# A change to a kernel

A Trainium2 kernel in raw Bass. Each change is traced through the code before it is run; then its result is given, and at the end why.

## The inputs

From the reference program:

~~~python
D_MODEL = 2048
BATCH = 1
SEQ = 256
DEPTH = 2
DEC_BATCH = 8
DEC_SEQ = 1
PAST_LEN = 256
PAGE_SIZE = 128
HS = 64
D_A = D_MODEL // 2
H_A = D_A // HS
R_W = 64
R_A = 64
R_V = 32
GN_EPS = 64e-5
HD = 64
D_B = D_MODEL // 2
H_B = D_B // HD
G_KV = 4
R_Q = H_B // G_KV
KV_W = G_KV * HD
CMP_LEN = 32
CMP_STRIDE = 16
CMP_HID = 128
SEL_LEN = 64
N_TOP = 16
WIN = 512
Q_BLOCK = 32
NUM_BUCKETS = 32
MAX_DIST = 128
SCALE = HD ** -0.5
A_COLS = 4 * D_A + R_W + R_A
B_COLS = 2 * D_B + 6 * KV_W + 3 * H_B
IN_COLS = A_COLS + B_COLS + 2 * D_MODEL
ALPHA = (2 * DEPTH) ** 0.25
BETA = (8 * DEPTH) ** -0.25
LN_EPS = 1e-5
NEG = -1e30
kernel_name = 'hybrid_rwkv7_nsa_decoder_step'
~~~

The reference program's inputs, by name, type and shape:

~~~text
x_prompt: float32 [1, 256, 2048]
x_sample: float32 [8, 1, 2048]
cache_kv: float32 [2, 20, 128, 4, 4, 64]
cache_win_kv: float32 [2, 8, 256, 2, 4, 64]
state_wkv: float32 [2, 8, 16, 64, 64]
state_shift: float32 [2, 8, 4224]
page_table: int32 [8, 2]
w_in: float32 [2, 2048, 11952]
mu_shift: float32 [2, 4224]
rw_w0: float32 [2, 1024]
rw_w2: float32 [2, 64, 1024]
rw_a0: float32 [2, 1024]
rw_a2: float32 [2, 64, 1024]
rw_kk: float32 [2, 1024]
rw_ka: float32 [2, 1024]
rw_rk: float32 [2, 16, 64]
rw_gn_g: float32 [2, 1024]
rw_gn_b: float32 [2, 1024]
rw_v0: float32 [1, 1024]
rw_v1: float32 [1, 1024, 32]
rw_v2: float32 [1, 32, 1024]
cmp_w1: float32 [2, 2, 2048, 128]
cmp_b1: float32 [2, 2, 128]
cmp_w2: float32 [2, 2, 128, 64]
cmp_b2: float32 [2, 2, 64]
rel_bias: float32 [32, 16]
w_up_a: float32 [2, 1024, 2048]
w_up_b: float32 [2, 1024, 2048]
w_out: float32 [2, 2048, 2048]
ln_g: float32 [2, 2048]
ln_b: float32 [2, 2048]
~~~

## The kernel

This version passes the check below. Parts that the changes do not touch are left out, as marked.

~~~python
import math
from contextlib import ExitStack
import numpy as np
import concourse.bass as bass
from concourse import mybir
F32 = mybir.dt.float32
I32 = mybir.dt.int32
ALU = mybir.AluOpType
ACT = mybir.ActivationFunctionType
AX = mybir.AxisListType
P = 128
D = 2048
KT = D // P
SEQ, NB = 256, 8
T = SEQ + NB
DEPTH = 2
HD = 64
NG, NH = 4, 16
R0, K0, V0, LO, Z0 = 0, 8, 16, 24, 25
Q0, KV0, GL, ZB0 = 33, 41, 53, 54
A_TILES = 33
# ... lines 22 to 29 left out
CMP_N = 2 * NSQ * 16
# ... lines 31 to 40 left out
MU, PW0, PA0, PKK, PKA, PRK, PGG, PGB, PV0 = 0, 33, 41, 49, 57, 65, 73, 81, 89
LNG, LNB, CB1, B2K = 97, 113, 129, 131
N_PAR = 132
OM, W0H, A0H, V0H, KA1 = 0, 33, 41, 49, 57
N_DER = 66
EPS = 65
HEAD = 12
SPLIT = 12
# ... lines 49 to 52 left out
N_SMALL = 10
SCAN_C = SMALL_C + N_SMALL * C
SEL_W = 98 + P
# ... lines 56 to 65 stand in the diff
HALF = T // 2
BLK = KT // 2
QK = BLK // 2
# ... lines 69 to 71 left out
FIRST = {}
for number, (kind, _) in enumerate(TILES):
# ... lines 74 to 87 left out
BEHIND_MIX[f"o{UNITS - 1}"] = 12
BEHIND_MIX.update({"as0": 20, "as1": 44, "as2": 8, "as3": 6})
def plan():
# ... lines 91 to 101 stand in the diff
        for name, n in BEHIND_MIX.items():
            m = upto[L, name] = min(m + n, first + N_TILES * KT)
        upto[L, "gates"] = first + N_TILES * KT
    return upto
# ... lines 106 to 124 left out
    return np.concatenate([np.asarray(m, np.float32) for m in parts], 1)
class Steps:
    def __init__(self, sem, rounds):
        self.sem, self.value, self.passed, self.names = sem, {}, [0], []
        for it, names in enumerate(rounds):
# ... lines 130 to 134 left out
    def done(self, ins, it, name):
        assert self.names[self.k] == (it, name), ((it, name), self.names[self.k])
        self.k += 1
        ins.then_inc(self.sem, 1)
def hybrid_trunk(nc, ins, outs):
    (x_t, w_all, par, sht, lora, v2w, v1, b2v, toep, bs, states, c_cmp, c_sel, c_win, w1d, w2d, page_table, c_mats, pick) = ins
    (y_t, kv_t, win_old, wkv_prompt, shift_t, wkv_sample) = outs
    n_phys = c_cmp.shape[1]
    with ExitStack() as ctx:
        def sb(name, shape, dt=F32):
            return ctx.enter_context(nc.sbuf_tensor(name, shape, dt))
        def sem(name):
            return ctx.enter_context(nc.semaphore(name))
        XT = sb("XT", [P, KT, T])
        H = sb("H", [P, H_TILES, T])
# ... lines 150 to 152 left out
        TOEP = sb("TOEP", [P, NH, 2 * P])
        BS = sb("BS", [P, KEYS + NBLK])
        PT = sb("PT", [P, DEPTH, N_PAR])
        PD = sb("PD", [P, DEPTH, N_DER])
        SHT = sb("SHT", [P, DEPTH, A_TILES, NB])
        SHO = sb("SHO", [P, A_TILES, NB + 1])
# ... lines 159 to 163 left out
        KNVC = sb("KNVC", [P, NSQ * 4 * HD])
        KN = KNVC[:, 0:8 * T].rearrange("p (t n) -> p t n", n=T)
# ... lines 166 to 186 left out
        PB = ctx.enter_context(nc.psum_tensor("PB", [P, 8, 512], F32))
# ... lines 188 to 232 left out
        SS = [(take(P, 4, P), take(P, 4, 2 * P)) for _ in range(3)]
# ... lines 234 to 256 left out
        LMA, LDA, LDQ, LVA = (take(P, T) for _ in range(4))
        flat = lambda a: a[:, :, :].rearrange("p t n -> p (t n)")
        block_of = lambda a, at: a[:, at:at + BLK * P].rearrange("p (k n) -> p k n", n=P)
# ... lines 260 to 273 stand in the diff
        d_state = [sem("states_loaded0"), sem("states_loaded1")]
        d_pt, d_w2 = sem("page_table_loaded"), sem("cmp_out_loaded")
        d_x = [sem(f"x_loaded{q}") for q in range(4)]
        d_att = [sem("att_loaded0"), sem("att_loaded1")]
# ... lines 278 to 283 stand in the diff
        scaled = sem("tile_scaled")
        S = {}
        def steps(phase, rounds, **engines):
            for e, names in engines.items():
                S[phase + "_" + e] = Steps(sem(phase + "_" + e), [names(i) if callable(names) else names for i in range(rounds)])
# ... lines 289 to 291 left out
        steps("low", DEPTH, v=" ".join(f"kk{i}" for i in range(8)) + " max rs kn kn2", a=lambda L: " ".join(f"sq{i}" for i in range(8)) + " lo" + (" vv" if L else "") + " sqrt", t=lambda L: ("vv " if L else "") + "ss bc bc2")
# ... lines 293 to 297 left out
        steps("mix", DEPTH, a="half tanh gates pick", t="v0 v1 v2 v3 gates pick", v="gl gate")
# ... lines 299 to 301 left out
        steps("cm", DEPTH * 2, a="ctx th", t="h out", v="x0 x x2 x3 x4 g out")
        steps("cb", DEPTH, t="sc pt", v="zero add max sub sum rc cg ok ps", a="exp pt")
        steps("sc", DEPTH * UNITS, t="s0 s", v="add max", a="exp")
        steps("pv", DEPTH * UNITS, t="pt0 pt1 o", v="rc cg ps", a="pt0 pt1")
# ... lines 306 to 311 stand in the diff
        steps("xa", DEPTH, a="scale")
        steps("op", DEPTH * PAIRS, t="st1 st2 st3 st4p st4", v="a11 d1 a22 d2 a21 b22 d3")
        steps("os", DEPTH * BOTH, v="s2 s4", p="s1 s3")
        steps("ot", DEPTH, v="t1a t3a t2a t4a t1b t3b t2b t4b t1c t3c t2c t4c t1d t3d t2d t4d")
# ... lines 316 to 319 left out
        def step(key, it, name):
            return S[key].sem, S[key].value[it, name]
        def on(eng, key, it, name):
            eng.wait_ge(*step(key, it, name))
        def before(eng, key, it):
            if S[key].passed[it]:
                eng.wait_ge(S[key].sem, S[key].passed[it])
# ... lines 327 to 343 stand in the diff
            return VF[:, t - V0, :] if kind == "v" and L == 0 else H[:, t, :]
        block = ctx.enter_context(nc.Block())
        @block.sync
        def _(sp):
            def load_x(q):
# ... lines 349 to 355 stand in the diff
                    load_block(L, 1, b)
                for g in range(2, UPS + 2):
                    old = L * UPS + g - 2
                    sp.wait_ge(*step("up_t", old, "st1b"))
                    sp.wait_ge(*step("os_p", L * BOTH + g - 2, "s3"))
                    sp.wait_ge(*step("os_v", L * BOTH + g - 2, "s4"))
                    load_block(L, g, 0)
                    load_block(L, g, 1)
                    sp.wait_ge(*step("up_t", old, "p4a"))
                    load_block(L, g, 2)
                    sp.wait_ge(*step("up_t", old, "p4b"))
                    load_block(L, g, 3)
                sp.wait_ge(*step("os_p", L * BOTH + UPS, "s3"))
                load_block(L, UPS + 2, 2)
                for j in range(2, PAIRS):
                    old, sums = L * PAIRS + j - 2, L * BOTH + UPS + j - 2
                    sp.wait_ge(*step("op_t", old, "st1"))
                    sp.wait_ge(*step("os_p", sums, "s3"))
                    sp.wait_ge(*step("os_v", sums, "s2"))
                    load_block(L, UPS + j, 0)
                    sp.wait_ge(*step("os_v", sums, "s4"))
                    load_block(L, UPS + j, 1)
                    if j + 1 < PAIRS:
                        sp.wait_ge(*step("os_p", sums + 1, "s3"))
                        load_block(L, UPS + j + 1, 2)
                    sp.wait_ge(*step("op_t", old, "st4p"))
                    load_block(L, UPS + j, 3)
            load_x(0)
# ... lines 384 to 396 stand in the diff
                    if n == 0 and half == 0:
                        load_x(1)
# ... lines 399 to 404 stand in the diff
                    load_block(L, 0, (10, 11, 13, 14).index(i - FIRST["ga"]))
            load_pairs(DEPTH - 1)
            for i, j in stores:
                if j <= SPLIT:
                    sp.wait_ge(*step("ln_a", DEPTH - 1, f"aff{j - 1}"))
                else:
                    sp.wait_ge(*step("ln_v", DEPTH - 1, "affv"))
                sp.dma_start(y_t[:, i:j, :], XT[:, i:j, :]).then_inc(st_y, 16)
            sp.wait_ge(st_y, 16 * len(stores))
        @block.gpsimd
        def _(po):
            def dma(out, in_, s):
                po.dma_start(out, in_).then_inc(s, 16)
# ... lines 418 to 438 stand in the diff
                        dma(win_old[L, 2 * hq + w], c_win[L, 2 * hq + w], st_win)
                        dma(wkv_prompt[L, 2 * hq + w], ST[:, NCH % 2, w, :], st_wkv)
                all_projected(po, L, "q", 7)
                dma(shift_t[L], SHO[:, :, :], st_shift)
                dma(kv_t[L], H[:, KV0:KV0 + 12, :], st_kv)
                if L + 1 < DEPTH:
                    po.wait_ge(*step("rw_t", (L + 1) * NQUAD - 1, "low"))
# ... lines 446 to 460 left out
                for h, i in enumerate(halves):
                    po.wait_ge(*step("rs_v", L, f"s2{h}"))
# ... lines 463 to 483 left out
                for odd in range(2):
                    po.wait_ge(*step("as_t", L, f"sc{odd}"))
                    for m in range(NB // 2):
                        b = 2 * m + odd
                        for pg in range(2):
# ... lines 489 to 495 stand in the diff
                    half = lambda a, k: a[:, :, k * QK * P:(k + 1) * QK * P]
                    two = lambda a: a.rearrange("p (h k) n -> p h (k n)", h=2)
                    pair_loaded(po, L, g, 2)
                    pair_loaded(po, L, g, 3)
                    if g:
                        po.wait_ge(*step("up_t", L * UPS + g - 1, "st2b"))
                        po.wait_ge(*step("os_v", L * BOTH + g - 1, "s2"))
# ... lines 503 to 506 left out
                for j in range(PAIRS):
# ... lines 508 to 511 left out
                    if j:
                        po.wait_ge(*step("op_t", L * PAIRS + j - 1, "st2"))
                    else:
                        po.wait_ge(*step("up_t", (L + 1) * UPS - 1, "st2b"))
                    po.wait_ge(*step("os_v", L * BOTH + g - 1, "s2"))
# ... lines 517 to 526 left out
        def _(pe):
# ... lines 528 to 531 left out
            def project(*place):
                while at[0] < UPTO[place]:
                    n, k = divmod(at[0], KT)
                    L, i = divmod(n, N_TILES)
# ... lines 536 to 542 stand in the diff
                            pe.wait_ge(*step("op_v", L * PAIRS - 1, "d3"))
# ... lines 544 to 550 stand in the diff
                        else:
                            pe.wait_ge(*step("ln_v", L - 1, "affv"))
                    rows, bank, start, stop = slice(0, P), 6 + s, k == 0, k == KT - 1
                    x = XT[:, k, :]
                    if kind == "gl":
                        rows, start, stop = slice(k % 2 * C, k % 2 * C + C), k < 2, k >= KT - 2
                    ins = mm(PB[rows, bank, 0:T], WT[:, s, k, 0:rows.stop - rows.start], x, start=start, stop=stop)
# ... lines 558 to 563 stand in the diff
                w = PW[g % 2]
                first, second = ([PB[:, 4 * h + 2 * (g % 2) + i, :] for h in range(2)] for i in range(2))
                tiles = (Z0, ZB0)
# ... lines 567 to 574 left out
                pe.wait_ge(*step("os_p", sums, "s3"))
                for h in range(2):
                    if g == 0:
                        pe.wait_ge(*step("ut_v", L, "t4" + "ab"[h]))
# ... lines 579 to 584 left out
                pe.wait_ge(*step("os_v", sums, "s2"))
                for h in range(2):
                    pe.wait_ge(*step("up_v", it, "f11" + "ab"[h]))
# ... lines 588 to 590 left out
                for h in range(2):
                    d, c = second[h][:, t0], second[h][:, t1]
                    pair_loaded(pe, L, g, 2 + h)
                    pe.wait_ge(*step("up_v", it, "v" + "ab"[h]))
# ... lines 595 to 597 left out
                    pe.wait_ge(*step("os_v", sums, "s4"))
# ... lines 599 to 601 left out
            def out_pair(L, j, begin, end):
                it, g = L * PAIRS + j, UPS + j
                sums = L * BOTH + g
                t0, t1 = slice(0, HALF), slice(HALF, T)
                w = PW[g % 2]
                first, second = PB[:, 4 + j % 2 * 2, :], PB[:, 5 + j % 2 * 2, :]
                a, b, d, c = first[:, t0], first[:, t1], second[:, t0], second[:, t1]
                for unit in range(begin, end):
# ... lines 610 to 626 left out
                    elif product == 2:
                        if k == 0:
                            pe.wait_ge(*step("os_p", sums, "s3"))
# ... lines 630 to 633 left out
                    elif product == 4:
                        if k == 0:
                            pe.wait_ge(*step("os_v", sums, "s2"))
# ... lines 637 to 643 left out
                    else:
                        if k == 0:
                            pe.wait_ge(*step("os_v", sums, "s4"))
# ... lines 647 to 649 left out
            both = [slice(a * C, a * C + C) for a in range(2)]
            other = lambda ra: both[1 - ra.start // C]
            up, low = (lambda ra: slice(ra.start, ra.start + 32)), (lambda ra: slice(ra.start + 32, ra.stop))
            each = [(c, ra) for c in range(NCH) for ra in both]
# ... lines 654 to 663 stand in the diff
                for k in range(8):
                    pe.wait_ge(*step("low_a", L, f"sq{k}"))
                    rows, sel = to_row(k)
                    ins = mm(PB[rows, 0, 0:T], sel, SQ[:, k, :], start=k < 4, stop=k >= 4)
# ... lines 668 to 673 stand in the diff
                mark("low_t", L, ins, "bc")
                project(L, "bc")
                pe.wait_ge(*step("low_v", L, "kn"))
# ... lines 677 to 680 left out
                for hq in range(NQUAD):
# ... lines 682 to 686 left out
                    if hq == 0:
                        pe.wait_ge(d_lora, 16 * (L + 1))
                        pe.wait_ge(*step("low_v", L, "kn2"))
                        pe.wait_ge(*step("low_a", L, "lo"))
# ... lines 691 to 919 left out
                for u in range(UNITS):
# ... lines 921 to 927 left out
                    s0, s1 = SS[u % 3]
# ... lines 929 to 1012 left out
                pe.wait_ge(*step("ln_v", L, f"sum{HEAD - 1}"))
# ... lines 1014 to 1016 left out
                for k in range(HEAD):
                    pe.wait_ge(*step("ln_a", L, f"hq{k // 4}"))
# ... lines 1019 to 1022 left out
                pe.wait_ge(*step("ln_a", L, "hv"))
                mm(PB[:, 1, 0:T], cm(ONES), LVA[:, :], start=True, stop=False)
                pe.wait_ge(*step("ln_v", L, f"sum{KT - 3}"))
                mm(PB[:, 0, 0:T], cm(ONES), LSUM[:, :], start=True, stop=False)
                pe.wait_ge(*step("op_v", (L + 1) * PAIRS - 1, "d3"))
                mm(PB[:, 0, 0:T], cm(ONES), XT[:, KT - 2, :], start=False, stop=False)
                mark("ln_t", L, mm(PB[:, 0, 0:T], cm(ONES), XT[:, KT - 1, :], start=False, stop=True), "mu")
                for k in range(HEAD, KT):
                    pe.wait_ge(*step("ln_a", L, f"sq{(k - HEAD) // 2}"))
                    mm(PB[:, 1, 0:T], cm(ONES), LSQ[:, k, :], start=False, stop=False)
                pe.wait_ge(*step("ln_v", L, "e"))
                mark("ln_t", L, mm(PB[:, 1, 0:T], ident, LDQ[:, :], start=False, stop=True), "var")
        @block.scalar
        def _(sc):
            act = nc.scalar.activation
            at = [0]
# ... lines 1039 to 1045 stand in the diff
                    n = at[0]
                    L, i = divmod(n, N_TILES)
                    kind, t = TILES[i]
                    s, u = n % 2, n // 2
# ... lines 1050 to 1063 stand in the diff
                        copy(H[:, t, :], psum).then_inc(tile_out[s], 1)
                    else:
                        if kind == "gb" and t == 9:
                            sc.wait_ge(*step("mix_t", L, "v3"))
                            sc.wait_ge(st_kv, 16 * (L + 1))
                        if kind == "ga" and t == 0:
                            sc.wait_ge(*step("gn_v", L, "out"))
                        act(H[:, t if kind == "ga" else GB_AT[t], :], psum, ACT.Tanh, scale=0.5).then_inc(tile_out[s], 1)
            for L in range(DEPTH):
# ... lines 1073 to 1078 stand in the diff
                if L:
                    sc.wait_ge(*step("low_t", L, "vv"))
                    mark("low_a", L, copy(VV1[:, :], PB[:, 1, 0:T]), "vv")
                sc.wait_ge(*step("low_v", L, "max"))
# ... lines 1083 to 1085 left out
                for hq in range(NQUAD):
# ... lines 1087 to 1094 left out
                    if hq == 0:
                        sc.wait_ge(*step("low_v", L, "kn2"))
                    wait(("rw_t", "low"))
# ... lines 1098 to 1249 left out
                for g in range(UPS):
                    it = L * UPS + g
                    first, second = ([PB[:, 4 * h + 2 * (g % 2) + i, 0:HALF] for h in range(2)] for i in range(2))
                    c = [PB[:, 4 * h + 2 * (g % 2) + 1, HALF:T] for h in range(2)]
                    f = (FA, FB)
                    for h in range(2):
                        name = "ab"[h]
                        sc.wait_ge(*step("up_t", it, "st1" + name))
# ... lines 1258 to 1260 left out
                    for h in range(2):
                        sc.wait_ge(*step("up_t", it, "st2" + "ab"[h]))
                        mark("up_a", it, copy(f[h][:, T + HALF:2 * T], c[h]), "d" + "ab"[h])
                    sc.wait_ge(*step("up_t", it, "st3"))
                    for h in range(2):
                        mark("up_a", it, copy(FU[h], first[h]), "u" + "ab"[h])
                for q in range(3):
                    sc.wait_ge(*step("ln_v", L, f"hc{q}"))
# ... lines 1269 to 1272 left out
                for q in range(2):
                    i = HEAD + 2 * q
                    sc.wait_ge(*step("ln_v", L, f"ycb{q}"))
# ... lines 1276 to 1278 left out
                for q, (i, j) in enumerate(parts):
                    if i < SPLIT:
                        sc.wait_ge(*step("ln_v", L, f"yn{q}"))
# ... lines 1282 to 1285 left out
        def _(ve):
            tt, ts, stt = nc.vector.tensor_tensor, nc.vector.tensor_scalar, nc.vector.scalar_tensor_tensor
            cp, red, recip = nc.vector.tensor_copy, nc.vector.tensor_reduce, nc.vector.reciprocal
            at, mixed = [0], [0]
            def spread(a, *shape):
                return a.broadcast_to(list(shape))
            def mix(*place):
                while (at[0] + 1) * KT <= UPTO[place]:
                    n = at[0]
                    L, i = divmod(n, N_TILES)
# ... lines 1296 to 1302 stand in the diff
                    dest = a_tile(L, kind, t)
                    ve.wait_ge(scaled, mixed[0])
# ... lines 1305 to 1316 stand in the diff
            mark("par_v", 0, ts(PD[:, :, V0H:V0H + 8], PT[:, :, PV0:PV0 + 8], 0.5, None, ALU.mult), "half")
            mark("par_v", 0, ts(PD[:, :, KA1:KA1 + 8], PT[:, :, PKA:PKA + 8], -1.0, 1.0, ALU.mult, ALU.add), "ka")
            mark("par_v", 0, nc.vector.memset(PD[:, :, EPS:EPS + 1], 4 * LN_EPS), "eps")
            for L in range(DEPTH):
                def own(key, name):
# ... lines 1322 to 1328 stand in the diff
                mark("low_v", L, recip(RN[:, :], RN[:, :]), "rs")
                mix(L, "ss")
                own("low_t", "bc")
                own("low_v", "kk7")
# ... lines 1333 to 1336 left out
                for hq in range(NQUAD):
# ... lines 1338 to 1349 left out
                    rr, kk, kn = H[:, pair, :], H[:, hp + K0:hp + K0 + 2, :], KN[:, pair, :]
# ... lines 1351 to 1462 left out
                for h in range(2):
                    i = slice(h * C // 2, (h + 1) * C // 2)
                    s4, m4_ = S4[:, i, :], M4[:, :, :]
# ... lines 1466 to 1515 left out
                for kd in range(2):
# ... lines 1517 to 1522 left out
                    first, last = (PB[:, 3 * h:3 * h + 2, 0:CMP_N].rearrange("p a (m n) -> p a m n", n=16) for h in range(2))
# ... lines 1524 to 1587 left out
                def biased(u):
                    it = L * UNITS + u
                    g2, r = divmod(u, 4)
                    s0, s1 = SS[u % 3]
# ... lines 1592 to 1694 left out
                for h, base in enumerate((Z0, ZB0)):
                    name = "ab"[h]
                    own("gn_v" if h == 0 else "zb_v", "out")
                    low, high = H[:, base:base + QK, :], H[:, base + QK:base + BLK, :]
                    t1, t2, t3, t4 = (UT[:, x, QK * h:QK * h + QK, :] for x in range(4))
# ... lines 1700 to 1706 left out
                def out_tokens(q):
# ... lines 1708 to 1710 left out
                    low, high = H[:, 2 * q:2 * q + 2, :], H[:, BLK + 2 * q:BLK + 2 * q + 2, :]
                    t1, t2, t3, t4 = (OT[:, x, ks, :] for x in range(4))
# ... lines 1713 to 1721 left out
                for g in range(UPS):
                    it = L * UPS + g
                    first, second = ([PB[:, 4 * h + 2 * (g % 2) + i, :] for h in range(2)] for i in range(2))
# ... lines 1725 to 1760 left out
                for j in range(PAIRS):
                    it = L * PAIRS + j
                    first, second = PB[:, 4 + j % 2 * 2, :], PB[:, 5 + j % 2 * 2, :]
# ... lines 1764 to 1768 left out
                    ve.wait_ge(*step("op_t", it, "st1"))
# ... lines 1770 to 1783 left out
                    ve.wait_ge(*step("op_t", it, "st2"))
# ... lines 1785 to 1794 left out
                    ve.wait_ge(*step("op_t", it, "st4"))
# ... lines 1796 to 1804 left out
                ve.wait_ge(*step("op_v", (L + 1) * PAIRS - 1, "d3"))
# ... lines 1806 to 1825 left out
                mark("ln_v", L, ins, "affv")
def packed(i):
    c, f = np.ascontiguousarray, np.float32
# ... lines 1829 to 1842 stand in the diff
        elif kind == "out":
            w[:, n] = w_out[:, :, :, t * P:t * P + P].transpose(0, 2, 1, 3)
# ... lines 1845 to 1900 left out
def unpacked(r):
# ... lines 1902 to 1908 left out
    old = np.concatenate([k_w, v_w], 3)[:, :, 1:]
# ... lines 1910 to 1922 left out
    arrays, ins, outs = {}, [], []
# ... lines 1924 to 1931 left out
~~~

## The check

Each version is built for the chip and then run in the instruction-level simulator with its race detector on. The run must end, and the outputs must be finite and agree with the reference within bounds. A version can fail by a data race, a semaphore race, a deadlock, NaN or inf, wrong values, a read of memory that it has not written, or a refusal by the build. The simulator fills memory that was never written with NaN and refuses most reads of bytes that still belong to an earlier tile.

## Change 1, to the kernel above

~~~diff
--- before.py
+++ after.py
@@ -56,10 +56,13 @@
 SELT_C = SCAN_C + SEQ + 2 + SEL_W
 MASK_C = SELT_C + 2 * P
 N_CONST = MASK_C + NB
-TILES = ([("lo", LO)] + [("v", V0 + i) for i in range(8)] + [("k", K0 + i) for i in range(8)] + [("r", R0 + i) for i in range(8)]
+TILES = ([("lo", LO)] + [("r", R0 + i) for i in range(2, 8)]
          + [("z", Z0 + i) for i in range(8)] + [("kv", KV0 + i) for i in range(12)] + [("gl", GL)] + [("q", Q0 + i) for i in range(8)]
          + [("zb", ZB0 + i) for i in range(8)] + [("gb", i) for i in range(16)] + [("ga", i) for i in range(16)])
 N_TILES = len(TILES)
+MAIN = [("v", V0 + i) for i in range(8)] + [("k", K0 + i) for i in range(8)] + [("r", R0 + i) for i in range(2)]
+MAINS = len(MAIN) // 2
+K_PAIR, R_PAIR = 4, 8
 PAIRED = [("up", i // 2 + i % 2 * 8) for i in range(16)] + [("out", i) for i in range(16)]
 UPS, PAIRS = 8, 8
 BOTH = UPS + PAIRS
@@ -91,11 +94,11 @@
     upto = {}
     for L in range(DEPTH):
         first = L * N_TILES * KT
-        m = upto[L, "start"] = first + (FIRST["r"] + 1) * KT
+        m = upto[L, "start"] = first + KT
         m = upto[L, "ss"] = m + 10
         m = upto[L, "bc"] = m + 10
         for hq in range(NQUAD):
-            m = upto[L, hq, "need"] = max(m, first + (FIRST["r"] + 2 * hq + 2) * KT)
+            m = upto[L, hq, "need"] = max(m, first + (FIRST["r"] + 2 * hq) * KT)
             for name, n in BEHIND.items():
                 m = upto[L, hq, name] = min(m + n, first + FIRST["zb"] * KT)
         m = upto[L, "mixers"] = first + FIRST["zb"] * KT
@@ -260,14 +263,18 @@
         queries = flat(H[:, Q0:Q0 + 8, :])
         PW = [[block_of(queries, 0), block_of(queries, BLK * P), block_of(KNVC, 0), block_of(KNVC, BLK * P)],
               [WT[:, 0, 0:BLK, :], WT[:, 0, BLK:KT, :], WT[:, 1, 0:BLK, :], WT[:, 1, BLK:KT, :]]]
+        spare = flat(H[:, ZB0:ZB0 + 8, :])
+        MW = [[block_of(queries, 0), block_of(queries, BLK * P), block_of(spare, 0), block_of(spare, BLK * P)], PW[1]]
         UWA = [queries[:, 0:KT * P].rearrange("p (h n) -> p h n", h=2), WT[:, 0].rearrange("p (h k) n -> p h (k n)", h=2)]
         UWB = [KNVC[:, 0:KT * P].rearrange("p (h n) -> p h n", h=2), WT[:, 1].rearrange("p (h k) n -> p h (k n)", h=2)]
         at_up = ARENA_N - 4 * BLK * HALF
         UT = ARENA[:, at_up:ARENA_N].rearrange("p (i k n) -> p i k n", i=4, n=HALF)
         OT = ARENA[:, at_up - 4 * BLK * HALF:at_up].rearrange("p (i k n) -> p i k n", i=4, n=HALF)
+        MT = OT
         assert used[0] <= at_up - 4 * BLK * HALF
         OS1, OS3, OS2, OS4 = (block_of(flat(TOEP), i * BLK * P) for i in range(4))
         FA, FB = flat(VT)[:, 0:2 * T], flat(VT)[:, 2 * T:4 * T]
+        FM = [FA, FB]
         FU = [flat(VT)[:, 4 * T + h * HALF:4 * T + (h + 1) * HALF] for h in range(2)]
         d_const, d_par, d_toep, d_lora, d_w1, d_page = (sem(n) for n in (
             "const_loaded", "params_loaded", "bias_loaded", "lora_loaded", "cmp_loaded", "pages_loaded"))
@@ -278,6 +285,7 @@
         st_shift, st_kv, st_wkv, st_swkv, st_win, st_y = (sem(n) for n in (
             "shift_stored", "kv_stored", "wkv_stored", "sample_wkv_stored", "window_copied", "y_stored"))
         w_in_slot = [[sem(f"weights_in_slot{s}{h}") for h in "ab"] for s in range(2)]
+        w_in_main = [sem(f"weights_in_main{b}") for b in range(4)]
         w_in_pair = [sem(f"weights_in_pair{b}") for b in range(4)]
         tile_done = [sem("tile_done0"), sem("tile_done1")]
         tile_out = [sem("tile_out0"), sem("tile_out1")]
@@ -306,6 +314,10 @@
         steps("po", DEPTH * UNITS, v="o")
         steps("as", DEPTH, t="sc0 sc1 pt o tr", a="exp pt os", v="zero q gm gsr add max rc cg ps back")
         steps("zb", DEPTH, a="tanh", v="sz out")
+        steps("mt", DEPTH, v="t1 t3 t2 t4")
+        steps("mp", DEPTH * MAINS, t="st1 st2 st3 st4p st4", v="f11 v y fin", a="c d u om")
+        steps("mm", DEPTH * MAINS, v="mixa mixb")
+        steps("ms", DEPTH * MAINS, v="s2 s4", p="s1 s3")
         steps("ut", DEPTH, v="t1a t3a t2a t4a t1b t3b t2b t4b")
         steps("up", DEPTH * UPS, t="st1a st1b st2a st2b st3 p4a st4a p4b st4b", v="f11a f11b va vb ya yb fa fb ga gb sum",
               a="ca cb da db ua ub")
@@ -327,17 +339,28 @@
         def mark(key, it, ins, name):
             S[key].done(ins, it, name)
         def projected(eng, L, kind, i=0):
-            n = L * N_TILES + FIRST[kind] + i
+            if kind == "r" and i < 2:
+                eng.wait_ge(*step("mm_v", L * MAINS + R_PAIR, "mix" + "ab"[i]))
+                return
+            n = L * N_TILES + FIRST[kind] + (i - 2 if kind == "r" else i)
             eng.wait_ge(tile_out[n % 2], n // 2 + 1)
         def all_projected(eng, L, kind, i):
             n = L * N_TILES + FIRST[kind] + i
             eng.wait_ge(tile_out[n % 2], n // 2 + 1)
             eng.wait_ge(tile_out[1 - n % 2], (n - 1) // 2 + 1)
-        def loads_of_slot(L, u):
-            return u + 1 + L * BOTH // 2
+        def pairs_in_slots(mains, boths):
+            return mains * (MAINS // 2) + boths * (BOTH // 2)
+        def loads_of_slot(L, i, u):
+            return u + 1 + pairs_in_slots(L + (i > 0), L)
+        def main_loaded(eng, L, m, b):
+            if m % 2:
+                before_it = L * N_TILES // 2 + (b < 2) + pairs_in_slots(L, L)
+                eng.wait_ge(w_in_slot[b // 2][b % 2], 16 * (before_it + m // 2 + 1))
+            else:
+                eng.wait_ge(w_in_main[b], 16 * (L * (MAINS // 2 + 1) + m // 2 + 1))
         def pair_loaded(eng, L, g, b):
             if g % 2:
-                eng.wait_ge(w_in_slot[b // 2][b % 2], 16 * ((L + 1) * N_TILES // 2 + L * BOTH // 2 + g // 2 + 1))
+                eng.wait_ge(w_in_slot[b // 2][b % 2], 16 * ((L + 1) * N_TILES // 2 + pairs_in_slots(L + 1, L) + g // 2 + 1))
             else:
                 eng.wait_ge(w_in_pair[b], 16 * (L * BOTH // 2 + g // 2 + 1))
         def a_tile(L, kind, t):
@@ -349,7 +372,34 @@
                 sp.dma_start(XT[:, 4 * q:4 * q + 4, :], x_t[:, 4 * q:4 * q + 4, :]).then_inc(d_x[q], 16)
             def load_block(L, g, b):
                 done = w_in_slot[b // 2][b % 2] if g % 2 else w_in_pair[b]
-                sp.dma_start(PW[g % 2][b], w_all[L, N_TILES + 2 * g + b // 2, :, BLK * (b % 2):BLK * (b % 2) + BLK, :]).then_inc(done, 16)
+                sp.dma_start(PW[g % 2][b], w_all[L, N_TILES + 2 * MAINS + 2 * g + b // 2, :, BLK * (b % 2):BLK * (b % 2) + BLK, :]).then_inc(done, 16)
+            def load_main(L, m, b):
+                done = w_in_slot[b // 2][b % 2] if m % 2 else w_in_main[b]
+                sp.dma_start(MW[m % 2][b], w_all[L, N_TILES + 2 * m + b // 2, :, BLK * (b % 2):BLK * (b % 2) + BLK, :]).then_inc(done, 16)
+            def load_mains(L):
+                if L:
+                    sp.wait_ge(*step("os_v", L * BOTH - 1, "s4"))
+                    sp.wait_ge(*step("op_t", L * PAIRS - 1, "st4p"))
+                load_main(L, 1, 3)
+                load_main(L, 1, 2)
+                sp.wait_ge(tile_done[0], L * N_TILES // 2 + 1)
+                load_main(L, 1, 0)
+                load_main(L, 1, 1)
+                sp.wait_ge(*step("ms_p", L * MAINS, "s3"))
+                load_main(L, 2, 2)
+                for m in range(2, MAINS):
+                    old = L * MAINS + m - 2
+                    sp.wait_ge(*step("mp_t", old, "st1"))
+                    sp.wait_ge(*step("ms_p", old, "s3"))
+                    sp.wait_ge(*step("ms_v", old, "s2"))
+                    load_main(L, m, 0)
+                    sp.wait_ge(*step("ms_v", old, "s4"))
+                    load_main(L, m, 1)
+                    if m + 1 < MAINS:
+                        sp.wait_ge(*step("ms_p", old + 1, "s3"))
+                        load_main(L, m + 1, 2)
+                    sp.wait_ge(*step("mp_t", old, "st4p"))
+                    load_main(L, m, 3)
             def load_pairs(L):
                 for b in range(4):
                     sp.wait_ge(tile_done[b // 2], (L + 1) * N_TILES // 2)
@@ -384,13 +434,25 @@
             for n in range(DEPTH * N_TILES):
                 L, i = divmod(n, N_TILES)
                 s, u = n % 2, n // 2
-                if L and i == 0:
+                last = L * MAINS + MAINS - 2
+                if i == 0 and L:
                     load_pairs(L - 1)
+                    sp.wait_ge(*step("op_t", L * PAIRS - 2, "st1"))
+                    sp.wait_ge(*step("os_p", L * BOTH - 2, "s3"))
+                    sp.wait_ge(*step("os_v", L * BOTH - 2, "s4"))
+                    for b in range(4):
+                        load_main(L, 0, b)
+                    sp.wait_ge(*step("op_t", L * PAIRS - 1, "st1"))
                     sp.wait_ge(*step("os_p", L * BOTH - 1, "s3"))
                     sp.wait_ge(*step("os_v", L * BOTH - 1, "s4"))
-                if L and i < 2:
-                    sp.wait_ge(*step("op_t", L * PAIRS - 1, "st1" if i == 0 else "st4p"))
-                elif u:
+                elif i == 1:
+                    load_mains(L)
+                    sp.wait_ge(*step("ms_p", last, "s3"))
+                    sp.wait_ge(*step("mp_t", last, "st4p"))
+                elif i == 2:
+                    sp.wait_ge(*step("mp_t", last, "st1"))
+                    sp.wait_ge(*step("ms_v", last, "s4"))
+                elif i > 2:
                     sp.wait_ge(tile_done[s], u)
                 for half in range(2):
                     sp.dma_start(WT[:, s, 8 * half:8 * half + 8, :], w_all[L, i, :, 8 * half:8 * half + 8, :]).then_inc(w_in_slot[s][half], 16)
@@ -399,6 +461,8 @@
                         load_x(2)
                     if n == 0 and half == 1:
                         load_x(3)
+                        for b in (0, 1, 3, 2):
+                            load_main(L, 0, b)
                 if i - FIRST["ga"] in (10, 11, 13, 14):
                     if i == FIRST["ga"] + 10:
                         sp.wait_ge(*step("zb_v", L, "out"))
@@ -418,21 +482,36 @@
             dma(PT[:, :, :], par, d_par)
             dma(SHT[:, :, :, :], sht, d_par)
             dma(PAGES[0:1, :], page_table, d_pt)
-            po.wait_ge(tile_done[0], 1)
+            add = nc.gpsimd.tensor_tensor
+            def main_sums(L, m):
+                it = L * MAINS + m
+                w = MW[m % 2]
+                main_loaded(po, L, m, 3)
+                main_loaded(po, L, m, 2)
+                if m:
+                    po.wait_ge(*step("mp_t", it - 1, "st2"))
+                    po.wait_ge(*step("ms_v", it - 1, "s2"))
+                elif L:
+                    po.wait_ge(*step("op_t", L * PAIRS - 1, "st2"))
+                    po.wait_ge(*step("os_v", L * BOTH - 1, "s2"))
+                mark("ms_p", it, add(OS1, w[2], w[3], ALU.add), "s1")
+                main_loaded(po, L, m, 0)
+                mark("ms_p", it, add(OS3, w[0], w[2], ALU.subtract), "s3")
+            main_sums(0, 0)
             dma(CM[:, :], c_mats, d_const)
             dma(PICK[:, :], pick, d_const)
             dma(WA2[:, :], lora[0], d_lora)
+            main_sums(0, 1)
             dma(V1[:, :, :], v1, d_const)
             dma(V2W[:, :], v2w, d_const)
             dma(B2V[:, :, :], b2v, d_const)
-            po.wait_ge(tile_done[0], 5)
             dma(BS[:, :], bs, d_toep)
-            dma(TOEP[:, :, :], toep, d_toep)
             po.wait_ge(d_pt, 16)
             for L in range(DEPTH):
-                if L:
-                    po.wait_ge(*step("op_t", L * PAIRS - 1, "st4"))
-                    dma(TOEP[:, :, :], toep, d_toep)
+                for m in range(0 if L else 2, MAINS):
+                    main_sums(L, m)
+                po.wait_ge(*step("mp_t", L * MAINS + MAINS - 1, "st4"))
+                dma(TOEP[:, :, :], toep, d_toep)
                 for hq in range(NQUAD):
                     po.wait_ge(*step("rw_v", L * NQUAD + hq, f"s{NCH - 1}"))
                     for w in range(2):
@@ -489,7 +568,6 @@
                             page = po.value_load(PAGES[0:1, b * 2 + pg:b * 2 + pg + 1], min_val=0, max_val=n_phys - 1)
                             dma(SVS[odd][:, m, pg, :].rearrange("p (a n) -> p a n", n=P), c_sel[L, page, :, 2:4, :], d_att[odd])
                         dma(SVS[odd][:, m, 2:4, :], c_win[L, b, :, 2:4, :], d_att[odd])
-                add = nc.gpsimd.tensor_tensor
                 po.wait_ge(*step("zb_v", L, "out"))
                 for g in range(UPS):
                     wa, wb = UWA[g % 2], UWB[g % 2]
@@ -536,7 +614,7 @@
                     kind, t = TILES[i]
                     s, u = n % 2, n // 2
                     if k == 0:
-                        pe.wait_ge(w_in_slot[s][0], 16 * loads_of_slot(L, u))
+                        pe.wait_ge(w_in_slot[s][0], 16 * loads_of_slot(L, i, u))
                         if u:
                             pe.wait_ge(tile_out[s], u)
                         if L and i == s:
@@ -544,7 +622,7 @@
                     if n == 0 and k % 4 == 0:
                         pe.wait_ge(d_x[k // 4], 16)
                     if k == 8:
-                        pe.wait_ge(w_in_slot[s][1], 16 * loads_of_slot(L, u))
+                        pe.wait_ge(w_in_slot[s][1], 16 * loads_of_slot(L, i, u))
                     if kind == "lo" and L:
                         if k < SPLIT:
                             pe.wait_ge(*step("ln_a", L - 1, f"aff{k}"))
@@ -558,6 +636,43 @@
                     if k == KT - 1:
                         ins.then_inc(tile_done[s], 1)
                     at[0] += 1
+            def main_pair(L, m):
+                it = L * MAINS + m
+                t0, t1 = slice(0, HALF), slice(HALF, T)
+                w = MW[m % 2]
+                first, second = PB[:, 2 + m % 2 * 2, :], PB[:, 3 + m % 2 * 2, :]
+                a, b, d, c = first[:, t0], first[:, t1], second[:, t0], second[:, t1]
+                if m > 1:
+                    pe.wait_ge(*step("mp_v", it - 2, "fin"))
+                main_loaded(pe, L, m, 0)
+                for k in range(BLK):
+                    mm(a, w[0][:, k, :], XT[:, k, t0], start=k == 0, stop=k == BLK - 1)
+                main_loaded(pe, L, m, 1)
+                for k in range(BLK):
+                    ins = mm(b, w[1][:, k, :], XT[:, BLK + k, t0], start=False, stop=k == BLK - 1, skip_group_check=True)
+                mark("mp_t", it, ins, "st1")
+                pe.wait_ge(*step("ms_p", it, "s3"))
+                if m == 0:
+                    pe.wait_ge(*step("mt_v", L, "t4"))
+                for k in range(BLK):
+                    mm(c, OS3[:, k, :], MT[:, 2, k, :], start=k == 0, stop=k == BLK - 1)
+                for k in range(BLK):
+                    ins = mm(d, OS1[:, k, :], MT[:, 0, k, :], start=False, stop=k == BLK - 1, skip_group_check=True)
+                mark("mp_t", it, ins, "st2")
+                pe.wait_ge(*step("ms_v", it, "s2"))
+                pe.wait_ge(*step("mp_v", it, "f11"))
+                for k in range(BLK):
+                    ins = mm(a, OS2[:, k, :], MT[:, 1, k, :], start=False, stop=k == BLK - 1, skip_group_check=True)
+                mark("mp_t", it, ins, "st3")
+                main_loaded(pe, L, m, 3)
+                pe.wait_ge(*step("mp_v", it, "v"))
+                for k in range(BLK):
+                    ins = mm(c, w[3][:, k, :], MT[:, 3, k, :], start=False, stop=k == BLK - 1, skip_group_check=True)
+                mark("mp_t", it, ins, "st4p")
+                pe.wait_ge(*step("ms_v", it, "s4"))
+                for k in range(BLK):
+                    ins = mm(d, OS4[:, k, :], XT[:, BLK + k, t1], start=False, stop=k == BLK - 1, skip_group_check=True)
+                mark("mp_t", it, ins, "st4")
             def up_pair(L, g):
                 it, sums = L * UPS + g, L * BOTH + g
                 t0, t1 = slice(0, HALF), slice(HALF, T)
@@ -654,10 +769,12 @@
             eight = [(q, ra) for q in range(2 * NCH) for ra in both]
             for L in range(DEPTH):
                 project(L, "start")
+                for m in range(MAINS):
+                    main_pair(L, m)
                 if L == 0:
                     pe.wait_ge(d_const, 80)
                 if L:
-                    all_projected(pe, L, "v", 7)
+                    pe.wait_ge(*step("mm_v", L * MAINS + K_PAIR - 1, "mixb"))
                     for k in range(8):
                         ins = mm(PB[32 * (k % 4):32 * (k % 4) + 32, 1, 0:T], V1[:, k, :], H[:, V0 + k, :], start=k < 4, stop=k >= 4)
                     mark("low_t", L, ins, "vv")
@@ -668,6 +785,7 @@
                 mark("low_t", L, ins, "ss")
                 project(L, "ss")
                 pe.wait_ge(*step("low_v", L, "rs"))
+                pe.wait_ge(*step("mp_v", L * MAINS + MAINS - 1, "fin"))
                 for k in range(6):
                     rows, sel = from_row(k)
                     ins = mm(PB[:, k, 0:T], sel, RN[rows, :], start=True, stop=True)
@@ -1039,7 +1157,7 @@
             def copy(out, in_):
                 return act(out, in_, ACT.Copy)
             def square(L, i):
-                projected(sc, L, "k", i)
+                sc.wait_ge(*step("mm_v", L * MAINS + K_PAIR + i // 2, "mix" + "ab"[i % 2]))
                 mark("low_a", L, act(SQ[:, i, :], H[:, K0 + i, :], ACT.Square, scale=PT[:, L, PKK + i:PKK + i + 1]), f"sq{i}")
             def take_out(*place):
                 while (at[0] + 1) * KT <= UPTO[place]:
@@ -1050,14 +1168,10 @@
                     at[0] += 1
                     sc.wait_ge(tile_done[s], u + 1)
                     psum = PB[:, 6 + s, 0:T]
-                    if kind in ("lo", "v", "k", "r", "z"):
+                    if kind in ("lo", "r", "z"):
                         if kind == "lo" and L == 0:
                             sc.wait_ge(*step("par_v", 0, "om"))
                         act(a_tile(L, kind, t), psum, ACT.Copy, scale=PD[:, L, OM + t:OM + t + 1]).then_inc(scaled, 1)
-                        if kind == "k" and t > K0:
-                            square(L, t - K0 - 1)
-                        if kind == "r" and t == R0:
-                            square(L, 7)
                     elif kind in ("kv", "q", "zb"):
                         act(H[:, t, :], psum, ACT.Copy, scale=SCALE if kind == "q" else 1.0).then_inc(tile_out[s], 1)
                     elif kind == "gl":
@@ -1073,6 +1187,25 @@
                 if L:
                     sc.wait_ge(st_shift, 16 * L)
                 take_out(L, "start")
+                for m in range(MAINS):
+                    it = L * MAINS + m
+                    first, second, f = PB[:, 2 + m % 2 * 2, :], PB[:, 3 + m % 2 * 2, :], FM[m % 2]
+                    sc.wait_ge(*step("mp_t", it, "st1"))
+                    if m > 1:
+                        sc.wait_ge(*step("mm_v", it - 2, "mixb"))
+                    mark("mp_a", it, copy(f[:, 0:HALF], first[:, 0:HALF]), "c")
+                    sc.wait_ge(*step("mp_t", it, "st2"))
+                    mark("mp_a", it, copy(f[:, T + HALF:2 * T], second[:, 0:HALF]), "d")
+                    if m > K_PAIR:
+                        for i in range(2):
+                            square(L, 2 * (m - 1 - K_PAIR) + i)
+                    sc.wait_ge(*step("mp_t", it, "st3"))
+                    mark("mp_a", it, copy(FU[m % 2], first[:, 0:HALF]), "u")
+                    sc.wait_ge(*step("mp_v", it, "fin"))
+                    for i in range(2):
+                        kind, t = MAIN[2 * m + i]
+                        ins = act(a_tile(L, kind, t), f[:, i * T:i * T + T], ACT.Copy, scale=PD[:, L, OM + t:OM + t + 1])
+                    mark("mp_a", it, ins, "om")
                 projected(sc, L, "lo")
                 act(TLO[0:C, :], H[0:C, LO, :], ACT.Tanh)
                 mark("low_a", L, copy(TLO[C:P, :], H[C:P, LO, :]), "lo")
@@ -1296,7 +1429,7 @@
                     kind, t = TILES[i]
                     s, u = n % 2, n // 2
                     at[0] += 1
-                    if kind not in ("lo", "v", "k", "r", "z"):
+                    if kind not in ("lo", "r", "z"):
                         continue
                     mixed[0] += 1
                     mu = PT[:, L, MU + t:MU + t + 1]
@@ -1305,12 +1438,65 @@
                     cp(SHO[:, t, :], PB[:, 6 + s, SEQ - 1:T])
                     stt(dest[:, 1:SEQ], PB[:, 6 + s, 0:SEQ - 1], mu, dest[:, 1:SEQ], ALU.mult, ALU.add)
                     stt(dest[:, SEQ:T], SHT[:, L, t, :], mu, dest[:, SEQ:T], ALU.mult, ALU.add).then_inc(tile_out[s], 1)
-                    k = 7 if kind == "r" and t == R0 else t - K0 - 1 if kind == "k" else -1
-                    if k >= 0:
-                        if k == 0 and L:
+            def main_mix(L, m):
+                f = FM[m % 2]
+                ve.wait_ge(*step("mp_a", L * MAINS + m, "om"))
+                for i in range(2):
+                    kind, t = MAIN[2 * m + i]
+                    x = f[:, i * T:i * T + T]
+                    mu = PT[:, L, MU + t:MU + t + 1]
+                    dest = a_tile(L, kind, t)
+                    cp(SHO[:, t, :], x[:, SEQ - 1:T])
+                    stt(dest[:, 1:SEQ], x[:, 0:SEQ - 1], mu, dest[:, 1:SEQ], ALU.mult, ALU.add)
+                    mark("mm_v", L * MAINS + m, stt(dest[:, SEQ:T], SHT[:, L, t, :], mu, dest[:, SEQ:T], ALU.mult, ALU.add), "mix" + "ab"[i])
+            def main_sums(L, m):
+                it = L * MAINS + m
+                w = MW[m % 2]
+                main_loaded(ve, L, m, 0)
+                ve.wait_ge(*step("ms_p", it, "s1"))
+                if m:
+                    ve.wait_ge(*step("mp_t", it - 1, "st3"))
+                mark("ms_v", it, tt(OS2, OS1, w[0], ALU.subtract), "s2")
+                main_loaded(ve, L, m, 1)
+                ve.wait_ge(*step("ms_v", it, "s2"))
+                if m:
+                    ve.wait_ge(*step("mp_t", it - 1, "st4"))
+                mark("ms_v", it, tt(OS4, w[1], OS2, ALU.subtract), "s4")
+            def main_tokens(L):
+                low, high = XT[:, 0:BLK, :], XT[:, BLK:KT, :]
+                t1, t2, t3, t4 = (MT[:, x] for x in range(4))
+                mark("mt_v", L, tt(t1, low[:, :, HALF:T], low[:, :, 0:HALF], ALU.subtract), "t1")
+                mark("mt_v", L, tt(t3, high[:, :, HALF:T], low[:, :, HALF:T], ALU.subtract), "t3")
+                ve.wait_ge(*step("mt_v", L, "t1"))
+                mark("mt_v", L, tt(t2, high[:, :, HALF:T], t1, ALU.subtract), "t2")
+                ve.wait_ge(*step("mt_v", L, "t2"))
+                mark("mt_v", L, tt(t4, high[:, :, 0:HALF], t2, ALU.subtract), "t4")
+            def main_pairs(L):
+                for m in range(MAINS):
+                    it = L * MAINS + m
+                    first, second, f = PB[:, 2 + m % 2 * 2, :], PB[:, 3 + m % 2 * 2, :], FM[m % 2]
+                    ve.wait_ge(*step("mp_a", it, "c"))
+                    mark("mp_v", it, tt(f[:, 0:HALF], f[:, 0:HALF], first[:, HALF:T], ALU.add), "f11")
+                    if m:
+                        main_mix(L, m - 1)
+                    ve.wait_ge(*step("mp_a", it, "d"))
+                    mark("mp_v", it, tt(f[:, T + HALF:2 * T], f[:, T + HALF:2 * T], second[:, HALF:T], ALU.add), "v")
+                    if m > K_PAIR:
+                        ve.wait_ge(*step("mm_v", it - 1, "mixb"))
+                        if m == K_PAIR + 1 and L:
                             ve.wait_ge(*step("as_t", L - 1, "o"))
-                        projected(ve, L, "k", k)
-                        mark("low_v", L, ts(KN[:, k, :], H[:, K0 + k, :], PT[:, L, PKK + k:PKK + k + 1], None, ALU.mult), f"kk{k}")
+                        for k in range(2 * (m - 1 - K_PAIR), 2 * (m - K_PAIR)):
+                            mark("low_v", L, ts(KN[:, k, :], H[:, K0 + k, :], PT[:, L, PKK + k:PKK + k + 1], None, ALU.mult), f"kk{k}")
+                    ve.wait_ge(*step("mp_a", it, "u"))
+                    ve.wait_ge(*step("mp_v", it, "v"))
+                    mark("mp_v", it, tt(f[:, T + HALF:2 * T], f[:, T + HALF:2 * T], FU[m % 2], ALU.add), "y")
+                    ve.wait_ge(*step("mp_t", it, "st4"))
+                    mark("mp_v", it, tt(f[:, HALF:HALF + T].rearrange("p (a n) -> p a n", n=HALF),
+                                        second[:, 0:T].rearrange("p (a n) -> p a n", n=HALF),
+                                        spread(FU[m % 2].unsqueeze(1), P, 2, HALF), ALU.add), "fin")
+                    if m + 1 < MAINS:
+                        main_sums(L, m + 1)
+                main_mix(L, MAINS - 1)
             ve.wait_ge(d_par, 32)
             mark("par_v", 0, ts(PD[:, :, OM:OM + A_TILES], PT[:, :, MU:MU + A_TILES], -1.0, 1.0, ALU.mult, ALU.add), "om")
             ts(PD[:, :, W0H:W0H + 16], PT[:, :, PW0:PW0 + 16], 0.5, None, ALU.mult)
@@ -1322,7 +1508,16 @@
                     ve.wait_ge(*step(key, L, name))
                 if L:
                     ve.wait_ge(st_shift, 16 * L)
+                if L:
+                    ve.wait_ge(*step("ln_a", L - 1, f"aff{SPLIT - 1}"))
+                    ve.wait_ge(*step("ln_v", L - 1, "affv"))
+                else:
+                    for q in range(4):
+                        ve.wait_ge(d_x[q], 16)
+                main_tokens(L)
+                main_sums(L, 0)
                 mix(L, "start")
+                main_pairs(L)
                 own("low_t", "ss")
                 mark("low_v", L, ts(RN[:, :], PB[:, 0, 0:T], 1e-24, None, ALU.max), "max")
                 own("low_a", "sqrt")
@@ -1829,14 +2024,14 @@
     out = {}
     x = np.concatenate([i["x_prompt"].reshape(SEQ, D), i["x_sample"].reshape(NB, D)], 0)
     out["x_t"] = c(x.T.reshape(KT, P, T).transpose(1, 0, 2))
-    w = np.zeros((DEPTH, N_TILES + len(PAIRED), P, KT, P), f)
+    w = np.zeros((DEPTH, N_TILES + len(MAIN) + len(PAIRED), P, KT, P), f)
     w_in = i["w_in"].reshape(DEPTH, KT, P, -1)
     heads = lambda a: a.reshape(*a.shape[:-1], 2, 2, 4, HD).swapaxes(-3, -2).reshape(a.shape)
     w_q, w_zb = heads(w_in[..., Q0 * P:Q0 * P + 8 * P]), heads(w_in[..., TAIL_COL:TAIL_COL + 8 * P])
     up_b = heads(i["w_up_b"].swapaxes(1, 2)).swapaxes(1, 2)
     ups = [a.reshape(DEPTH, 8, P, D) for a in (i["w_up_a"], up_b)]
     w_out = i["w_out"].reshape(DEPTH, KT, P, D)
-    for n, (kind, t) in enumerate(TILES + PAIRED):
+    for n, (kind, t) in enumerate(TILES + MAIN + PAIRED):
         if kind == "up":
             for h in range(2):
                 w[:, n, :, 8 * h:8 * h + 8, :] = ups[h][:, :, :, t * P:t * P + P].transpose(0, 2, 1, 3)
~~~

### Trace

1. The diff in order.
- TILES loses eight v, eight k and r0, r1. MAIN holds those 18 tiles as MAINS = 9 pairs. K_PAIR = 4, R_PAIR = 8.
- `plan` rebases "start" and "need".
- MW, MT and FM are new views: `queries`, H tiles ZB0.., WT, OT and VT.
- Semaphores `w_in_main` and steps mt, mp, mm, ms are added.
- `projected`, `loads_of_slot`, `main_loaded` and `pair_loaded` count differently.
- SP gets `load_main`, `load_mains` and new waits for i = 0, 1, 2.
- Pool gets `main_sums`; the TOEP load moves after the pairs.
- PE gets `main_pair` on banks 2..5, a new v wait and a new `fin` wait.
- Scalar gets a loop of copies, squares and om scaling.
- Vector gets `main_tokens`, `main_sums`, `main_pairs`, `main_mix`.
- Packing writes TILES + MAIN + PAIRED.

2. Counts. TILES is 1+6+8+12+1+8+8+16+16 = 76, still even, so layer 1 keeps slot parity. Packed indices: main pair m at 76+2m, pairs at `N_TILES + 2 * MAINS + 2 * g`, i.e. 76+18+2g. These match. FIRST["r"] = 1 stands for r2, and `i - 2 if kind == "r"` corrects it. r0, r1 are MAIN 16, 17, hence m = 8 = R_PAIR; k is MAIN 8..15, hence m = 4..7.

3. Are the slot counts right? Odd m = 1,3,5,7 gives 4 loads per layer, even m gives 5. For L=0, m=1, b=0: slot 0 already holds tile 0, so `(b < 2)` adds 1 and the wait is 16*2. For b=3: 16*1, since tile 1 loads after. For L=1, m=1, b=0: 38 + 1 + (4+8) + 1 = 52; earlier loads are 38 tiles, 4 mains, 8 pairs, tile 0, then this one: 52. Tile i=2, L=0: u=1, 2 + 4 = 6; tile 0, four mains, this: 6. Pair g=1, L=0: 38+4+1 = 43. All agree, and even mains use L*5 + m//2 + 1.

4. Can two loads share a semaphore in flight? The DMA page of the Trainium skill says that intermediate counts identify nothing when two transfers fill one semaphore. Each reload waits on a consumer that itself waited for the previous load. Block 2 waits on `s3`, block 0 on `st1`, `s3`, `s2`, block 1 on `s4`, block 3 on `st4p`. Those are also exactly the readers of each block: Pool reads 2, 3, 0; Vector 0, 1; PE 0, 1, 3. Tile 1 waits for m=7's `s3` and `st4p`; tile 2 for its `st1` and `s4`. No overlap.

5. Algebra. OS1=w2+w3, OS3=w0-w2, OS2=OS1-w0, OS4=w1-OS2; t1=B12-B11, t3=B22-B12, t2=B22-t1, t4=B21-t2. After st1, a=P1, b=P2; f11=P1+P2=C11. After st2, c=P7, d=P5; v=P5+P7. st3 makes a=P1+P6=U. y=U+P5+P7=C22. st4p adds w3*t4 to c, st4 adds OS4*B22 to d. fin puts d+U at f[HALF:T] = C12 and c+U at f[T:T+HALF] = C21. Correct Winograd. fin and f11 and y write disjoint ranges.

6. Written bits. `a` opens with start at k=0, which clears the whole bank; b then runs start=False and overwrites. Likewise c starts, d follows in the same bank. The PSUM page states that clearing covers the 2 KiB bank, so b and d begin clean, and c or a later accumulates on set bits.

7. Bank conflicts? PE writes the second bank while Scalar copies `first` (c). st3 waits `f11`, which waits Scalar's c. Vector's v waits Scalar's d; st4p waits v. Scalar's u reads `first` after st3 while fin reads `second`. PE returns to a bank pair at m+2 after `fin` of m, and y before it waited on u. Entering layer 1, banks 4, 5 were read by out pair 6; `project(L, "start")` waits `affv`, later than d3. After the mains, `from_row` into banks 0..5 waits for m=8's `fin`; vv and ss use banks 1 and 0 only.

8. Buffers f and FU. Scalar's c at m waits `mm_v` it-2 `mixb`; FU is rewritten after Scalar waited on `fin` of m-1. om waits fin; main_mix waits om; kk waits `mixb`. y waits `mp_v` v for its same-engine read, s4 waits s2, t2 waits t1, t4 waits t2. Operands: each Vector op has at most one PSUM input, all start at partition 0, Pool touches SBUF only.

9. OS buffers. Pool's s1 at m waits for st2 and s2 of m-1, the readers of OS1 and, for s3, OS3. Vector's s2 waits st3, s4 waits st4. At layer 1, m=0, Pool waits `op_t` st2 and `os_v` s2, and Vector stands after `affv`, later than d3. TOEP is loaded after m=8's st4, which needed s4.

10. Does anything deadlock? m=0: tile 0 finishes, st1; scalar c; s3 from Pool; st2; s2 issued before `mix`; f11; st3; d; v; st4p; s4; st4; fin; om. Then `main_sums(1)` on Vector needs s1(1), which needs only st2(0), s2(0) and blocks 2, 3 of WT slot 1. SP loads main 2 block 2 after s3(0), blocks 0 and 1 after st1, s2, s4, then waits s3(1) before block 3; Pool's s3(1) does not need main 2. Middle, m=5: Scalar issues d before `square`, which waits mix(4), and Vector runs mix(4) after f11(5), before waiting for d(5). Last: m=8 squares 6, 7, then mix(8) after om(8). No cycle. Pool's constant loads come after sums 0 and 1; PE asks `d_const, 80` after the mains, and there are five such DMAs.

11. Step names in order: mp_a c d u om; low_a sq0..7 before lo; low_v kk0..7 before max; mm_v mixa mixb. Assertions hold.

12. Prefetch at layer 1: `load_main(1, 0, b)` overwrites `queries` and H ZB0... Pair 14's blocks 0, 1 are released by st1, s3, s4 at index -2. ZB0 tiles were read by the `ut` token sums and by PE in `up_pair`, before that point. Whether LSQ or another omitted buffer lies over those tiles is not printed. MT = OT lies outside `used[0]`, by the printed assert; layer 1's tokens follow d3. XT at layer 1 is guarded by aff11 and affv, at layer 0 by all four d_x.

13. Project plan. The tile term of "need" for hq=0..3 is tiles 1, 3, 5, 7, covering lo and r2..r7. bc = 36 ends tile 1 at position 32, the same phase as before (start+20). Unprinted uses of `projected` with "k" or "v" would raise a KeyError; the printed ones were all replaced. The added 11 semaphores cannot be summed against the limit from what is printed.

14. Weighing: no printed fault. The riskiest access is the early weight load into H's ZB0 tiles for layer 1, closed by the `op_t` L*PAIRS-2 `st1` wait following the token sums and PE's reads in `up_pair`. Residual doubt: omitted aliases (SQ, LSQ) and semaphore totals. The forecast is a pass.

Verdict before the run: it passes the check (chance of passing: 77 in 100).

### Result

The version passed the check.

## Why change 1 passed

A near version deadlocked:

~~~text
DeadlockException: Deadlock detected!
simulate(): machine quiescent with 35 timeline(s) still parked — deadlock:
  core 0 I-1059: parked on SemWait { wait: SyncWait { sync_type: semaphore, id: 129, ant_name: Some("weights_in_main3"), wait_mode: sem_ge_imm, wait_value: Some(96), wait_reg: None }, receive_overhead_ns: 8 }
  core 0 I-15393: parked on SemWait { wait: SyncWait { sync_type: semaphore, id: 143, ant_name: Some("rw_t"), wait_mode: sem_ge_imm, wait_value: Some(45), wait_reg: None }, receive_overhead_ns: 8 }
[cut]
~~~

From that version to this one:

~~~diff
--- before.py
+++ after.py
@@ -513,9 +513,4 @@
                 po.wait_ge(*step("mp_t", L * MAINS + MAINS - 1, "st4"))
                 dma(TOEP[:, :, :], toep, d_toep)
-            po.wait_ge(d_pt, 16)
-            for L in range(DEPTH):
-                if L:
-                    po.wait_ge(*step("op_t", L * PAIRS - 1, "st4"))
-                    dma(TOEP[:, :, :], toep, d_toep)
                 for hq in range(NQUAD):
                     po.wait_ge(*step("rw_v", L * NQUAD + hq, f"s{NCH - 1}"))
~~~

The place most easily broken is Pool's program order. Its layer-1 sums must come after its layer-0 body, because the weights they wait for are loaded only once layer 0's output pairs are well advanced. Here one loop, `for L in range(DEPTH):`, runs `main_sums`, the TOEP load and then the rest of layer L, so `main_sums(1, 0)` comes after layer 0's body.

The near version closed that loop after `dma(TOEP[:, :, :], toep, d_toep)` and opened a second one for the body. Pool then reached layer 1's sums with layer 0's body unissued. `main_loaded` for L=1, m=0, b=3 asks for 16 * (1 * 5 + 0 + 1) = 96 on `w_in_main[3]`. Layer 0 makes five loads there (m = 0, 2, 4, 6, 8), 80 in all. That matches the message: `weights_in_main3`, `wait_value: Some(96)`. The instruction is Pool's: the only other wait for that value is PE's in `main_pair(1, 0)`, which stands behind `ms_p` `s3` of the same pair, and Pool makes that step only after this wait.

The sixth load is SP's `load_main(L, 0, b)` at L=1. It follows `load_pairs(L - 1)` and a wait on `os_p` `L * BOTH - 2`, whose sums Pool makes in the body it never reached. That is a cycle. The wait on `rw_t` for 45 is likely downstream; the printed lines do not trace it. The rule comes from the code: an in-order engine cannot pass its own wait.

On a chip. No chip run of this version is shown, and a pass in the simulator leaves that open.

The trace in hindsight. The forecast was right. Step 10 is nearest to deciding, but it walks only layer 0 and never tests Pool's passage from layer 0's body to `main_sums(1, 0)`, where the near version failed. Step 3's count "even m gives 5" supplies the 80 against 96.

Step 10 is false in "Pool's constant loads come after sums 0 and 1": `CM` and `PICK` are issued between `main_sums(0, 0)` and `main_sums(0, 1)`; only `V1`, `V2W` and `B2V` follow both. The five loads, 80, stand.

Step 13 gives only the tile term of "need", but the code takes `max(m, ...)`, and m is already 36 positions at hq=0.

Steps 12 and 13 left unprinted aliases, unprinted `projected` calls and the semaphore total open. The pass settles those for the check only.

To carry over. When per-layer sums move onto an in-order engine, check at the layer boundary that its first wait of layer 1 is fed by loads that need no work which that engine issues later. Compare the wait's value with what layer 0's loads alone can reach.
